# A change to a kernel

A Trainium2 kernel in raw Bass. Each change is traced through the code before it is run; then its result is given, and at the end why.

## The inputs

From the reference program:

~~~python
D_MODEL = 1024
BATCH = 1
SEQ = 256
DEPTH = 1
N_HEADS = 8
HEAD_DIM = 64
ATTN_WIDTH = N_HEADS * HEAD_DIM
KV_RANK = 128
IDX_HEADS = 8
IDX_DIM = 64
TOPK_MAX = 256
Q_BLOCK = 128
CHUNK = 128
GMLP_GROUPS = 4
GMLP_GROUP_DIM = 128
GMLP_WIDTH = GMLP_GROUPS * GMLP_GROUP_DIM
NUM_BUCKETS = 32
MAX_DISTANCE = 128
N_GROUPS = 4
EXPERTS_PER_GROUP = 8
N_EXPERTS = N_GROUPS * EXPERTS_PER_GROUP
TOP_K_INNER = 2
D_FF_EXPERT = 256
EPS = 1e-6
IN_SIZES = (ATTN_WIDTH, KV_RANK, IDX_HEADS * IDX_DIM, IDX_DIM, IDX_HEADS, GMLP_WIDTH, GMLP_WIDTH, D_MODEL, D_MODEL)
IN_COLS = ATTN_WIDTH + KV_RANK + IDX_HEADS * IDX_DIM + IDX_DIM + IDX_HEADS + 2 * GMLP_WIDTH + 2 * D_MODEL
DEPTH_2 = 2
D_RG = D_MODEL
RG_HEADS = 8
RG_HEAD_DIM = D_RG // RG_HEADS
D_ML = D_MODEL
ML_HEADS = 4
ML_HEAD_DIM = D_ML // ML_HEADS
D_MIX = D_RG + D_ML
D_IN = 2 * D_RG + 3 * D_ML
CONV_WIDTH = 4
RG_C = 8.0
ML_CHUNK = 128
_drawn_inputs = setup_inputs
def setup_inputs(seed=0):
    out = dict(first_inputs(seed))
    for name, value in second_inputs(seed + 1).items():
        if name != "x":
            out[name + "_2"] = value
    return out
def setup_inputs(seed=0):
    import zlib
    import numpy as np
    out = dict(_drawn_inputs(seed))
    spreads = {}
    factors = {'kv_norm_g': 4.859,
     'ln_v_g': 8.0,
     'ln_v_b': 8.0,
     'b_spatial': 8.0,
     'norm2_g': 3.461,
     'router_group_b': 3.947,
     'router_expert_b': 3.647,
     'final_norm_g': 5.505,
     'norm_g_2': 8.0,
     'rg_conv_b_2': 6.334,
     'rg_w_a_2': 3.06,
     'rg_b_a_2': 8.0,
     'rg_b_x_2': 8.0,
     'ml_conv_b_2': 8.0,
     'ml_w_if_2': 8.0,
     'ml_norm_g_2': 8.0,
     'final_g_2': 2.854}
    for name, (base, spread) in spreads.items():
        noise = np.random.default_rng([zlib.crc32(name.encode()), seed]).standard_normal(out[name].shape)
        drawn = base * np.exp(spread * noise) if base else spread * noise
        out[name] = __import__('jax').numpy.asarray(drawn.astype(out[name].dtype))
    for name, factor in factors.items():
        out[name] = (out[name] * factor).astype(out[name].dtype)
    return out
~~~

## The kernel

This version passes the check below. Parts that the changes do not touch are left out, as marked.

~~~python
from contextlib import ExitStack
import numpy as np
import concourse.bass as bass
from concourse import mybir
F32 = mybir.dt.float32
ALU = mybir.AluOpType
ACT = mybir.ActivationFunctionType
AX = mybir.AxisListType
P = 128
T = 256
TT = T // P
D = 1024
KB = D // P
HEADS, HD = 8, 64
RANK = 128
TOPK = min(256, T // 4)
BUCKETS = 32
GROUPS, GDIM = 4, 128
EG, EPG = 4, 8
EXPERTS = EG * EPG
FF = 256
EPS = 1e-6
LAYERS = 2
MLH, MLD = 4, 256
TAPS = 4
PAD = TAPS - 1
XW = T + 4
VW = MLD + 1
CW = 256
RING = 6
SLOTS = 64
PAIRS = EXPERTS // 2
BIG = 1e30
MASKED, TAKEN = -1e38, -3e38
SCALE = HD ** -0.5
IDX_SCALE = (8 ** -0.5) * (64 ** -0.5)
C_Q, C_CKV, C_QI, C_KI, C_WI, C_U, C_V, C_GA, C_GB = 0, 512, 640, 1152, 1216, 1224, 1736, 2248, 3272
V_NORM, V_ADA, V_RCW, V_MCW, V_RCB, V_BA, V_BX, V_LAM = 0, 8, 32, 64, 96, 104, 112, 120
OUT_ORDER = ((0, 0), (0, 1), (1, 0), (1, 1), (0, 2), (1, 2), (0, 3), (1, 3))
LOG1P = [1.0 / k for k in (17, 15, 13, 11, 9, 7, 5, 3)]
class Banks:
    def __init__(self, banks, done, free):
        self.banks, self.done, self.free = banks, done, free
        self.put, self.got, self.names = 0, 0, {}
    def acquire(self, pe, name=None):
        n = self.put
        self.put += 1
        self.names[name] = n + 1
        if n >= len(self.banks):
            pe.wait_ge(self.free, n + 1 - len(self.banks))
        return self.banks[n % len(self.banks)]
    def take(self, eng):
        n = self.got
        self.got += 1
        eng.wait_ge(self.done, n + 1)
        return self.banks[n % len(self.banks)]
    def upto(self, name):
        return self.names[name]
    def bank(self, n):
        return self.banks[(n - 1) % len(self.banks)]
class Chain:
    def __init__(self, eng, sem):
        self.eng, self.sem, self.count = eng, sem, {}
    def skip(self, sem, n):
        self.count[sem.name] = self.count.get(sem.name, 0) + n
    def __call__(self, ins, sem=None):
        sem = sem or self.sem
        n = self.count.get(sem.name, 0) + 1
        self.count[sem.name] = n
        ins.then_inc(sem, 1)
        self.eng.wait_ge(sem, n)
def build(nc, a, out):
    with ExitStack() as ctx:
        def sb(name, shape):
            return ctx.enter_context(nc.sbuf_tensor(name, shape, F32))
        def sem(name):
            return ctx.enter_context(nc.semaphore(name))
        psum = [ctx.enter_context(nc.psum_tensor(f"bank{i}", [P, 512], F32)) for i in range(8)]
        ring = [sb(f"ring{i}", [P, KB * CW]) for i in range(RING)]
# ... lines 80 to 82 left out
        rxp = sb("rxp", [P, KB * XW])
# ... lines 84 to 106 left out
        csil = sb("csil", [P, KB])
        adac = sb("adac", [P, LAYERS, 3 * KB])
        allone = sb("allone", [P, P])
# ... lines 110 to 120 left out
        most = ctx.enter_context(nc.sbuf_tensor("most", [P, 1], mybir.dt.int32))
# ... lines 122 to 169 left out
        ye = z1[:, 0:D]
        combT = s7[:, 0:512].rearrange("p (q t) -> p q t", q=2)
        pick = mxp[:, 512:1024].rearrange("p (q t s) -> p q t s", q=2, t=TT)
        pickw = mxp[:, 1024:1536].rearrange("p (q t s) -> p q t s", q=2, t=TT)
        slotno = mxp[:, 1536:1536 + SLOTS]
        upto = rxp[:, 512:512 + P]
        csil32 = rxp[:, 896:896 + KB * 32].rearrange("p (k n) -> p k n", k=KB)
        quarters = rxp[:, 1152:1152 + CW]
        every32 = rxp[:, 1408:1409]
        key = rxp[:, 768:768 + TT * EXPERTS].rearrange("p (t e) -> p t e", t=TT)
        member = rxp[:, 832:832 + TT * EXPERTS].rearrange("p (t e) -> p t e", t=TT)
        norm2 = oth_t[:, 1024:2048]
        gfin = gateB
        rxv = rxp[:, :].rearrange("p (b t) -> p b t", b=KB)
        mxv = mxp[:, :].rearrange("p (b t) -> p b t", b=KB)
        def v8(s):
            return s[:, 0:2048].rearrange("p (b t) -> p b t", b=KB)
# ... lines 187 to 205 left out
        relscr = nc.dram_tensor("rel_scratch", (HEADS, 512), F32)
        relscr_ap = relscr.ap() if hasattr(relscr, "ap") else relscr
        diag = bass.AP(relscr_ap.tensor, 0, [[1, P], [512, HEADS], [1, T]])
        def bcast(ap, n):
            return bass.AP(ap.tensor, ap.offset, [[0, P], [1, n]])
        def r8(ap):
            return ap.rearrange("(k p) -> k p", p=P)
        A = Banks(psum[0:4], sem("a_done"), sem("a_free"))
        B = Banks(psum[4:8], sem("b_done"), sem("b_free"))
        slot_full = [sem(f"slot_full{i}") for i in range(RING)]
        chunk_used = sem("chunk_used")
        s_act, s_dve, s_pool = sem("act_step"), sem("dve_step"), sem("pool_step")
        S = {n: sem(n) for n in (
# ... lines 219 to 223 left out
            "gate_done", "down_done", "down_out", "gfin_loaded", "x_stored", "mod_ready", "conv_ready", "rg_gate", "rg_root_wanted",
            "rg_root", "mconv_ready", "mtanh_ready", "mc_ready", "pads_ready", "lf_wanted", "lf_ready",
            "row_wanted", "row_ready", "kw_ready", "hh_ready", "hq_ready",
            "layer_done", "sp_wanted", "sp_ready", "csil_wanted", "csil_tanh", "hT_ready", "ln_loaded",
            "norm2_loaded", "routed", "most_ready", "slots_ready", "gather_done", "gather_ready", "combT_done",
            "combT_ready", "ye_ready", "mixed", "heT_done", "heT_ready", "down_half",
            "rg_done", "oth_ready", "ckv_ready", "xg_ready", "zm_ready", "ident_ready", "ws_loaded")}
        def cols_of(w, c, n=CW):
            return w[:, c:c + n].rearrange("(k p) c -> p k c", p=P)
        w_in = a["w_in"][0]
        chunks = []
        def add(*parts):
            chunks.append(parts)
        full = lambda t: t[:, :].rearrange("p (k c) -> p k c", k=KB)
        def colpart(lo, n):
            return lambda t: full(t)[:, :, lo:lo + n]
        add((colpart(0, 128), cols_of(w_in, C_CKV, 128)), (colpart(128, 64), cols_of(w_in, C_KI, 64)),
            (colpart(192, 64), cols_of(w_in, C_KI, 64)))
        ada_left = [(l, j) for l in range(LAYERS) for j in range(3 * D // CW)]
        def add_ada(n=1):
            for _ in range(n):
                l, j = ada_left.pop(0)
                add((full, cols_of(a["w_ada_2"][l], j * CW)))
        for c in (C_Q, C_QI, C_U, C_V):
            for j in range(2):
                add((full, cols_of(w_in, c + j * CW)))
                add_ada()
        for c in (C_GA, C_GB):
            for j in range(4):
# ... lines 253 to 266 left out
        def addt(*parts):
            tail.append(parts)
# ... lines 269 to 291 left out
        fill_value, filled = [], [0] * RING
# ... lines 293 to 295 left out
        chunk_free = []
        @block.tensor
        def _(pe):
            state = {"n": 0, "free": 0, "ada": 0}
            def chunk(k=None):
                n = state["n"]
                state["n"] += 1
                pe.wait_ge(slot_full[n % RING], fill_value[n])
                return ring[n % RING]
            def tr(dst, src, k=P):
                return pe.transpose(dst, src, ident[0:k, 0:k])
            def transpose_x(ready, tag):
                pe.wait_ge(S["xn_ready"], ready)
                for kb in range(KB):
                    b = B.acquire(pe, f"hT{tag}{kb}")
                    for tt in range(TT):
                        m = tr(b[:, tt * P:(tt + 1) * P], xn[:, tt, kb * P:(kb + 1) * P])
                    m.then_inc(B.done, 1)
            def projT(w, m, rhs, pool, name=None, nk=KB, k0=0):
                b = pool.acquire(pe, name)
                for kb in range(nk):
                    mm = pe.matmul(b[:, 0:T], w[:, (k0 + kb) * CW + m * P:(k0 + kb) * CW + (m + 1) * P], rhs[:, kb, :],
                                   start=(kb == 0), stop=(kb == nk - 1))
                mm.then_inc(pool.done, 1)
                return mm
            def used(pool=A, mm=None):
                if mm is None:
                    chunk_free.append((pool.done, pool.put))
                else:
                    state["free"] += 1
                    mm.then_inc(chunk_used, 1)
                    chunk_free.append((chunk_used, state["free"]))
            def ada_columns():
                n = state["ada"] - 1
                pe.wait_ge(A.free, A.upto(f"ada{n}"))
                b = A.acquire(pe, f"adac{n}")
                for m in range(2):
                    mm = pe.matmul(b[:, m:m + 1], quarters[:, m * P:(m + 1) * P], every32, start=True, stop=True)
                mm.then_inc(A.done, 1)
            def ada_job():
                n = state["ada"]
                state["ada"] += 1
                if n:
                    state["ada"] = n
                    ada_columns()
                    state["ada"] = n + 1
                else:
                    pe.wait_ge(S["csil_ready"], 1)
                w = full(chunk())
                b = A.acquire(pe, f"ada{n}")
                for k in range(2):
                    for quarter in range(4):
                        kb = 2 * quarter + k
                        mm = pe.matmul(b[32 * quarter:32 * (quarter + 1), 0:CW], csil32[:, kb, :], w[:, kb, :],
                                       start=(k == 0), stop=(k == 1))
                mm.then_inc(A.done, 1)
                used()
            pe.wait_ge(S["ident_ready"], 1)
            pe.wait_ge(S["rows_loaded"], 16 * 4)
            b = B.acquire(pe, "colA")
            tr(b[:, 0:25], rowsA[0:25, :], 25).then_inc(B.done, 1)
            transpose_x(1, "A")
            pe.wait_ge(B.free, B.upto("hTA7"))
# ... lines 359 to 381 left out
            b = B.acquire(pe, "relrow")
            pe.matmul(b[0:HEADS, :], relw, reltab, start=True, stop=True).then_inc(B.done, 1)
            pe.wait_ge(S["const_ready"], 1)
            for name in ("q", "qi"):
# ... lines 386 to 392 left out
            for tt in range(TT):
                ns = (tt + 1) * P
                for h in range(HEADS):
                    o = (h % 2) * 64
                    b = A.acquire(pe, f"idx{tt}{h}")
                    pe.matmul(b[:, 0:ns], qiT[o:o + 64, h // 2, tt * P:(tt + 1) * P], kiT[o:o + 64, 0:ns],
                              start=True, stop=True).then_inc(A.done, 1)
            pe.wait_ge(S["ckv_ready"], 1)
            b = B.acquire(pe, "cT")
            for tt in range(TT):
# ... lines 403 to 406 left out
            for m in range(4):
                b = A.acquire(pe, f"K{m}")
                pe.matmul(b[:, 0:T], wuk[:, m * P:(m + 1) * P], cT, start=True, stop=True).then_inc(A.done, 1)
            for tt in range(TT):
                b = A.acquire(pe, f"V{tt}")
                pe.matmul(b[:, :], cT[:, tt * P:(tt + 1) * P], wuv, start=True, stop=True).then_inc(A.done, 1)
            for j in range(2):
                w = chunk()
# ... lines 415 to 435 left out
            def gate_job():
                if not gate_jobs:
                    return
                j, m = gate_jobs.pop(0)
                if m == 0:
                    gst["w"] = chunk()
                projT(gst["w"], m, hT, A, f"g{2 * j + m}")
                if m == 1:
                    used()
                    ada_job()
            for h in range(HEADS + 1):
                gate_job()
                if h < HEADS:
                    o = (h % 2) * 64
                    for tt in range(TT):
# ... lines 451 to 455 left out
                        pe.matmul(b[:, 0:ns], qT[o:o + 64, h // 2, tt * P:(tt + 1) * P], kvT[o:o + 64, h // 2, 0:ns],
                                  start=False, stop=True).then_inc(B.done, 1)
                gate_job()
                if h >= 1:
# ... lines 460 to 511 left out
            NR = EG + EXPERTS
            for tt in range(TT):
                for kb in range(KB):
                    pe.matmul(b[:, tt * NR:(tt + 1) * NR], hT[:, kb, tt * P:(tt + 1) * P], rt_w[:, kb, :],
                              start=(kb == 0), stop=False)
                mm = pe.matmul(b[:, tt * NR:(tt + 1) * NR], ones[0:1, :], rt_b[0:1, :], start=False, stop=True)
            mm.then_inc(B.done, 1)
            for _ in range(4):
                ada_job()
            ada_columns()
            pe.wait_ge(S["routed"], 1)
            b = B.acquire(pe, "rank")
            pe.matmul(b[:, 0:EXPERTS], upto, member[:, 0, :], start=True, stop=True)
            pe.matmul(b[:, EXPERTS:2 * EXPERTS], upto, member[:, 1, :], start=True, stop=False)
            pe.matmul(b[:, EXPERTS:2 * EXPERTS], allone[:, :], member[:, 0, :], start=False, stop=True)
            for tt in range(TT):
# ... lines 528 to 534 left out
            def of_pair(p, k):
                n0 = E0 + k
                return n0 % RING, p * 16 + fill_value[n0]
            def loaded(w):
                pe.wait_ge(slot_full[w[0]], w[1])
                return ring[w[0]]
            def gather(p, q, first=False):
# ... lines 542 to 554 left out
            def gate_up_own(p):
                pe.wait_ge(S["gather_ready"], p * 2 + 2)
                for c, done in ((0, S["gate_done"]), (1, S["gu_done"])):
                    wt = [full(loaded(of_pair(p, 2 * c + par))) for par in range(2)]
                    for kb in range(KB):
                        for par in range(2):
                            half = slice(par * SLOTS, (par + 1) * SLOTS)
                            mm = pe.matmul(psum[3][half, c * FF:(c + 1) * FF], hgT[:, kb, half], wt[par][:, kb, :],
                                           start=(kb == 0), stop=(kb == KB - 1))
                            if kb == KB - 1:
                                mm.then_inc(done, 1)
# ... lines 566 to 578 left out
            def turn(p):
                pe.wait_ge(S["he_ready"], p + 1)
                for k in range(2):
                    mm = tr(psum[3][:, k * P:(k + 1) * P], he[:, k * P:(k + 1) * P])
                mm.then_inc(S["heT_done"], 1)
            def mix(p, q):
                pe.wait_ge(S["ye_ready"], p * 2 + 2)
                pe.wait_ge(S["combT_ready"], p + 1)
                for r in range(4):
                    if not isinstance(p, int) or 4 * p + r >= 2:
                        pe.wait_ge(S["down_out"], p * 8 + (2 * r - 2))
                    pe.matmul(psum[(7, 4)[r % 2]][:, :], combT[:, q, (r // 2) * P:(r // 2 + 1) * P],
                              ye[:, (r % 2) * 512:(r % 2 + 1) * 512], start=True, stop=True) \
                        .then_inc(S["mixed"], 1)
            def pair(p, q):
                gate_up_own(p)
                if not isinstance(p, int) or p >= 1:
                    mix(p - 1, 1 - q)
                turn(p)
                if not isinstance(p, int) or p + 1 < PAIRS:
                    gather(p + 1, 1 - q)
                down_own(p)
# ... lines 601 to 643 left out
            for l in range(LAYERS):
# ... lines 645 to 669 left out
                def out_gate(j):
                    w = full(chunk())
                    for tt in range(TT):
                        b = A.acquire(pe, f"mo{l}{j}{tt}")
                        for kb in range(KB):
                            mm = pe.matmul(b[:, 0:CW], hT[:, kb, tt * P:(tt + 1) * P], w[:, kb, :],
                                           start=(kb == 0), stop=(kb == KB - 1))
                        mm.then_inc(A.done, 1)
                    used()
# ... lines 679 to 682 left out
                def headT(w, src, name):
                    for h in range(MLH):
                        b = A.acquire(pe, f"{name}{l}{h}")
                        for m in range(2):
                            for k in range(2):
                                mm = pe.matmul(b[:, m * T:(m + 1) * T], w[:, 2 * h + k, m * P:(m + 1) * P],
                                               src(2 * h + k), start=(k == 0), stop=(k == 1))
                        mm.then_inc(A.done, 1)
# ... lines 691 to 735 left out
                def z_job():
                    m = z_left.pop(0)
                    if m % 2 == 0:
                        zst["w"] = chunk()
                    projT(zst["w"], m % 2, hT, A, f"mz{l}{m}")
                    if m % 2:
                        used()
# ... lines 743 to 749 left out
                for c in range(TT):
                    for h in range(MLH):
                        b = A.acquire(pe, f"E{l}{c}{h}")
                        pe.matmul(b[:, 0:P], rows[:, 3, c * P:(c + 1) * P], sel4[:, h, :], start=True, stop=False)
                        pe.matmul(b[:, 0:P], sel4[:, h, :], rows[:, 5, c * P:(c + 1) * P], start=False, stop=False)
                        pe.matmul(b[:, 0:P], ident[:, :], later[:, :], start=False, stop=True).then_inc(A.done, 1)
                        b = B.acquire(pe, f"St{l}{c}{h}")
                        for k in range(2):
# ... lines 758 to 772 left out
                    if c == 0:
                        pe.wait_ge(S["kw_ready"], MLH * (l + 1))
                        pe.wait_ge(S["rg_done"], l + 1)
                        for h in range(MLH):
                            for k in range(2):
                                b = A.acquire(pe, f"C{l}{h}{k}")
                                pe.matmul(b[:, 0:VW], knat[:, h, k * P:(k + 1) * P], vaug[:, 0, h, :],
                                          start=True, stop=True).then_inc(A.done, 1)
                        pe.wait_ge(A.free, A.upto(f"C{l}31"))
                assert not z_left
# ... lines 783 to 808 left out
        def _(sp):
            sp.dma_start(x[:, 0, :], a["x"][0, 0:P, :]).then_inc(S["x_loaded"], 16)
            sp.dma_start(x[:, 1, :], a["x"][0, P:T, :]).then_inc(S["x_loaded"], 16)
            def load_layer_rows():
                for l in range(LAYERS):
                    for row, src in ((V_NORM, r8(a["norm_g_2"][l])), (V_ADA, r8(a["b_ada_2"][l])),
                                     (V_RCW, a["rg_conv_w_2"][l].rearrange("j (k p) -> (j k) p", p=P)),
                                     (V_MCW, a["ml_conv_w_2"][l].rearrange("j (k p) -> (j k) p", p=P)),
                                     (V_RCB, r8(a["rg_conv_b_2"][l])), (V_BA, r8(a["rg_b_a_2"][l])),
                                     (V_BX, r8(a["rg_b_x_2"][l])), (V_LAM, r8(a["rg_lambda_2"][l]))):
                        sp.dma_start(rowsL[row:row + src.shape[0], l, :], src).then_inc(S["rowsL_loaded"], 16)
                    sp.dma_start(rowsM[0:8, l, :], r8(a["ml_conv_b_2"][l])).then_inc(S["rowsL_loaded"], 16)
                    sp.dma_start(rowsM[8:16, l, :], r8(a["ml_norm_g_2"][l])).then_inc(S["rowsL_loaded"], 16)
            def load(n, parts):
                if n >= RING:
                    sp.wait_ge(*chunk_free[n - RING])
                for dst, src in parts:
                    sp.dma_start(dst(ring[n % RING]), src).then_inc(slot_full[n % RING], 16)
            for n, parts in enumerate(chunks):
                load(n, parts)
                if n == 1:
                    load_layer_rows()
            def expert_part(e, kind):
                k = 2 if kind == "w_down" else KB
                return (lambda t: t[:, :].rearrange("p (k c) -> p k c", k=k),
                        a[kind][0, e].rearrange("(k p) c -> p k c", p=P))
# ... lines 835 to 838 left out
            with sp.Fori(1, PAIRS) as i:
                for k, (kind, used_sem, per_expert) in enumerate(kinds):
                    for par in range(2):
                        n0 = E0 + 2 * k + par
                        sp.wait_ge(used_sem, i * (2 * per_expert) + (par - 1) * per_expert)
                        dst, src = expert_part(i * 2 + par, kind)
                        sp.dma_start(dst(ring[n0 % RING]), src).then_inc(slot_full[n0 % RING], 16)
            for n, parts in enumerate(tail):
                load(L0 + n, parts)
            for tt in range(TT):
                sp.wait_ge(S["layer_done"], LAYERS + tt + 1)
                sp.dma_start(out[0, tt * P:(tt + 1) * P, :], xn[:, tt, :]).then_inc(S["x_stored"], 16)
            sp.wait_ge(S["x_stored"], 32)
        @block.scalar
        def _(act):
            step = Chain(act, s_act)
            f = act.activation
            def roots(n, view):
                act.wait_ge(S["root_wanted"], n)
                step(f(view, view, ACT.Sqrt), S["root_ready"])
            def sumsq():
                for tt in range(TT):
                    step(f(squares[:, tt, :], x[:, tt, :], ACT.Square, accum_out=small[:, tt:tt + 1]), S["ssq_ready"])
            def out_copy(dst, n, func=ACT.Copy, **k):
                b = A.take(act)
                step(f(dst, b[:, 0:n], func, **k), A.free)
            ada = {"n": 0}
            def ada_columns():
                l, j = divmod(ada["n"] - 1, 3 * D // CW)
                out_copy(adac[:, l, 2 * j:2 * j + 2], 2)
            def ada_job():
                if ada["n"]:
                    ada_columns()
                ada["n"] += 1
                out_copy(quarters, CW)
            for dst, src in ((rowsA[0:8, :], r8(a["norm1_g"][0])), (rowsA[8:16, :], r8(a["norm2_g"][0])),
                             (rowsA[16:17, :], a["kv_norm_g"]), (rowsA[17:25, :], r8(a["c_2"][0]))):
                act.dma_start(dst, src).then_inc(S["rows_loaded"], 16)
            act.dma_start(relw, a["rel_bias"]).then_inc(S["rel_loaded"], 16)
            act.dma_start(reltab, a["bucket_of_distance"]).then_inc(S["rel_loaded"], 16)
            act.wait_ge(S["x_loaded"], 32)
# ... lines 880 to 921 left out
            def gate_job():
                if gates:
                    t, m = gates.pop(0)
                    out_copy(t[:, m, :], T, ACT.Tanh, scale=0.5)
                    if m % 2:
                        ada_job()
# ... lines 928 to 952 left out
            roots(4, small[:, 2:4])
            act.wait_ge(S["exp_wanted"], 1)
            step(f(rt[:, 8:8 + TT * EG], rt[:, 8:8 + TT * EG], ACT.Exp), S["exp_ready"])
            ada_job()
            act.wait_ge(S["exp_wanted"], 2)
            step(f(rt[:, 32:32 + TT * EPG], rt[:, 32:32 + TT * EPG], ACT.Exp), S["exp_ready"])
            for _ in range(3):
                ada_job()
            ada_columns()
            act.wait_ge(S["most_ready"], 1)
            fullest = act.value_load(most[0:1, 0:1], min_val=0, max_val=T)
            def gathered(p, q):
                for hf in range(2):
                    act.wait_ge(S["gather_done"], p * 2 + (hf + 1))
                    f(hgT[:, 4 * hf:4 * hf + 4, :], psum[hf][:, :].rearrange("p (b s) -> p b s", b=4), ACT.Copy) \
                        .then_inc(S["gather_ready"], 1)
                act.wait_ge(S["combT_done"], p + 1)
                f(combT[:, q, :], psum[2][:, 0:T], ACT.Copy).then_inc(S["combT_ready"], 1)
# ... lines 971 to 983 left out
            def gate_tanh(e, par):
                act.wait_ge(S["gu_done"], e + 1)
                if isinstance(e, int) and e < 2:
                    pass
                else:
                    act.wait_ge(S["he_ready"], e - 1)
                f(thg[:, par, :], psum[par][:, :], ACT.Tanh, scale=0.5).then_inc(S["tanh_gate"], 1)
# ... lines 991 to 1007 left out
            roots(5, small[:, 2:4])
            act.wait_ge(S["xg_ready"], 2)
            for tt in range(TT):
                step(f(squares[:, tt, :], xn[:, tt, :], ACT.Square, accum_out=small[:, 8 + tt:9 + tt]), S["ssq_ready"])
            roots(6, small[:, 10:12])
            for l in range(LAYERS):
                if l == 0:
                    act.wait_ge(S["xg_ready"], 2)
                else:
                    act.wait_ge(S["layer_done"], l)
# ... lines 1018 to 1029 left out
                for h in range(KB):
                    step(f(aa[:, h, :], thr[:, h, :], ACT.Exp, scale=n4[:, 1, h:h + 1], bias=n4[:, 1, h:h + 1]))
                    step(f(tl[:, h, :], thr[:, h, :], ACT.Tanh, scale=n4[:, 0, h:h + 1], bias=n4[:, 0, h:h + 1]),
                         S["rg_gate"])
                def silu_part(dst, th_dst, name):
                    for m in range(KB):
                        b = A.take(act)
                        step(f(dst[:, m, :], b[:, 0:T], ACT.Copy))
                        step(f(th_dst[:, m, :], b[:, 0:T], ACT.Tanh, scale=0.5), A.free)
# ... lines 1039 to 1048 left out
                def out_gate(j):
                    for tt in range(TT):
                        out_copy(oth[:, tt, j * CW:(j + 1) * CW], CW, ACT.Tanh, scale=0.5)
# ... lines 1052 to 1066 left out
                for hp in range(2):
                    b = A.take(act)
                    step(f(knat[:, 2 * hp:2 * hp + 2, :], b[:, :].rearrange("p (h c) -> p h c", h=2), ACT.Copy,
                           scale=MLD ** -0.5), A.free)
                act.wait_ge(S["rg_done"], l + 1)
                for h in range(MLH):
                    b = A.take(act)
# ... lines 1074 to 1080 left out
                def z_job():
                    m = z_left.pop(0)
                    b = A.take(act)
                    step(f(zm[:, m, :], b[:, 0:T], ACT.Copy))
                    if m >= 2:
                        act.wait_ge(S["zm_ready"], l * KB + m - 1)
                    step(f(zth[m % 2], b[:, 0:T], ACT.Tanh, scale=0.5), A.free)
                act.wait_ge(S["row_wanted"], l + 1)
# ... lines 1089 to 1093 left out
                for c in range(TT):
# ... lines 1095 to 1110 left out
                    if c == 0:
                        for h in range(MLH):
                            for k in range(2):
                                out_copy(caug[:, h, k, :], VW)
                act.wait_ge(S["zm_ready"], (l + 1) * KB)
                step.skip(A.free, 8)
                A.got += 8
# ... lines 1118 to 1122 left out
                roots(7 + 2 * l, small[:, 24:32])
            act.wait_ge(S["layer_done"], LAYERS)
            sumsq()
            roots(6 + 2 * LAYERS, small[:, 2:4])
        @block.vector
        def _(v):
            step = Chain(v, s_dve)
            tsc, stt, tten = v.tensor_scalar, v.scalar_tensor_tensor, v.tensor_tensor
            roots_n = {"n": 0, "ssq": 0}
            def rstd(dst, src, scale):
                roots_n["n"] += 1
                step(tsc(dst, src, scale, EPS, ALU.mult, ALU.add), S["root_wanted"])
                v.wait_ge(S["root_ready"], roots_n["n"])
                step(v.reciprocal(dst, dst))
            def norm_x():
                roots_n["ssq"] += 2
                v.wait_ge(S["ssq_ready"], roots_n["ssq"])
                rstd(small[:, 2:4], small[:, 0:2], 1.0 / D)
            def take_hT(scale, shift=None):
                for kb in range(KB):
                    b = B.take(v)
                    if shift is None:
                        step(tsc(hT[:, kb, :], b[:, 0:T], scale[:, kb:kb + 1], None, ALU.mult), B.free)
                    else:
                        step(tsc(hT[:, kb, :], b[:, 0:T], scale[:, kb:kb + 1], shift[:, kb:kb + 1], ALU.mult, ALU.add),
                             B.free)
            def log1p(dst, e, y, t):
                step(tsc(t, e, 2.0, None, ALU.add))
                step(v.reciprocal(t, t))
                step(tten(y, e, t, ALU.mult))
                step(tten(t, y, y, ALU.mult))
                step(tsc(dst, t, LOG1P[0], None, ALU.mult))
                for c in LOG1P[1:]:
                    step(stt(dst, dst, c, t, ALU.add, ALU.mult))
                step(stt(dst, dst, 1.0, y, ALU.add, ALU.mult))
                step(tsc(dst, dst, 2.0, None, ALU.mult))
# ... lines 1159 to 1161 left out
                step(ins, S["xn_ready"]) if tt == 1 else step(ins)
            b = B.take(v)
            step(v.tensor_copy(colA[:, 0:25], b[:, 0:25]), B.free)
            take_hT(colA[:, 0:8])
            v.wait_ge(S["csil_tanh"], 1)
            step(stt(csil[:, :], csil[:, :], 1.0, colA[:, 17:25], ALU.add, ALU.mult))
            step(tsc(csil[:, :], csil[:, :], 0.5, None, ALU.mult))
            step(v.tensor_copy(csil32, csil[:, :].unsqueeze(2).broadcast_to([P, KB, 32])), S["csil_ready"])
            v.wait_ge(A.free, A.upto("ckv1"))
            rstd(small[:, 6:8], small[:, 4:6], 1.0 / RANK)
            for tt in range(TT):
                ins = tsc(ckv[:, tt, :], ckv[:, tt, :], small[:, 6 + tt:7 + tt], None, ALU.mult)
                step(ins, S["ckv_ready"]) if tt == 1 else step(ins)
            for l in range(LAYERS):
# ... lines 1176 to 1261 left out
            NR = EG + EXPERTS
            step(v.tensor_copy(logit[:, :, :], b[:, 0:TT * NR].rearrange("p (t n) -> p t n", t=TT)), B.free)
            v.wait_ge(S["const_ready"], 1)
            def each(t, n):
                return t.unsqueeze(2).broadcast_to([P, TT, n])
            def rt3(c, n):
                return rt[:, c:c + TT * n].rearrange("p (t n) -> p t n", t=TT)
# ... lines 1269 to 1272 left out
            def first_max(onehot, vals, n, t1):
                descs = desc[:, 0:n].unsqueeze(1).broadcast_to([P, TT, n])
                step(v.tensor_reduce(t1, vals, AX.X, ALU.max))
                step(tten(onehot, vals, each(t1, n), ALU.is_equal))
                step(tten(onehot, onehot, descs, ALU.mult))
                step(v.tensor_reduce(t1, onehot, AX.X, ALU.max))
                step(tten(onehot, descs, each(t1, n), ALU.is_equal))
# ... lines 1280 to 1312 left out
            def slots(p, q):
                if not isinstance(p, int) or p >= 2:
                    v.wait_ge(S["combT_done"], p - 1)
                for tt in range(TT):
                    for j in range(2):
                        e = p * 2 + j
                        es = slice(e, e + 1) if isinstance(e, int) else bass.ds(e, 1)
                        js = slice(j * SLOTS, (j + 1) * SLOTS)
                        tsc(pick[:, q, tt, js], slotno, key[:, tt, es], None, ALU.is_equal) \
                            .then_inc(S["slots_ready"], 1)
                        tsc(pickw[:, q, tt, js], slotno, key[:, tt, es], comb[:, tt, es], ALU.is_equal, ALU.mult) \
                            .then_inc(S["slots_ready"], 1)
            def act_own(p):
                v.wait_ge(S["tanh_gate"], p + 1)
                stt(sg[:, 0:FF], thgs, 1.0, psum[3][:, 0:FF], ALU.add, ALU.mult).then_inc(S["silu_ready"], 1)
                v.wait_ge(S["silu_ready"], p + 1)
                tten(he, psum[3][:, FF:2 * FF], sg[:, 0:FF], ALU.mult).then_inc(S["he_ready"], 1)
                v.wait_ge(S["he_ready"], p + 1)
            def mix_add(p):
                for r in range(4):
                    v.wait_ge(S["mixed"], p * 4 + (r + 1))
                    if r == 0 and not (isinstance(p, int) and p == 0):
                        v.wait_ge(S["down_out"], p * 8)
                    xs = x[:, r // 2, (r % 2) * 512:(r % 2 + 1) * 512]
                    tten(xs, psum[(7, 4)[r % 2]][:, :], xs, ALU.add).then_inc(S["down_out"], 2)
            def pair(p, q):
                act_own(p)
                if not isinstance(p, int) or p >= 1:
                    mix_add(p - 1)
                if not isinstance(p, int) or p + 2 < PAIRS:
                    slots(p + 2, q)
            def gu(e, par):
                v.wait_ge(S["tanh_gate"], e + 1)
                v.scalar_tensor_tensor(sg[:, :], thg[:, par, :], 1.0, psum[par][:, :], ALU.add, ALU.mult) \
                    .then_inc(S["silu_ready"], 1)
                v.wait_ge(S["silu_ready"], e + 1)
                v.tensor_tensor(heT[:, par, :, :], psum[2 + par][:, :].rearrange("p (b t) -> p b t", b=2),
                                sg[:, :].rearrange("p (b t) -> p b t", b=2), ALU.mult).then_inc(S["he_ready"], 1)
                v.wait_ge(S["he_ready"], e + 1)
            def down_add(e):
                for tt in range(TT):
                    for hf in range(2):
                        k = 2 * tt + hf
                        v.wait_ge(S["down_done"], e * 4 + (k + 1))
                        if k == 0 and not (isinstance(e, int) and e == 0):
                            v.wait_ge(S["down_out"], e * 4)
                        xs = x[:, tt, hf * 512:(hf + 1) * 512]
                        v.scalar_tensor_tensor(xs, psum[4 + k][:, :], comb[:, tt, bass.ds(e, 1)] if not isinstance(e, int)
                                               else comb[:, tt, e:e + 1], xs, ALU.mult, ALU.add) \
                            .then_inc(S["down_out"], 1)
# ... lines 1363 to 1374 left out
                def pair_all(p):
                    for par in range(2):
                        gu(p * 2 + par, par)
                    for par in range(2):
                        down_add(p * 2 + par)
                pair_all(0)
                with v.Fori(1, PAIRS) as i:
                    pair_all(i)
            v.wait_ge(S["down_out"], 4 * EXPERTS)
            def modulation(l):
                mod = adac[:, l, :]
                if l == 0:
                    v.wait_ge(A.free, A.upto("adac23"))
                step(tten(mod, mod, colL[:, l, V_ADA:V_ADA + 3 * KB], ALU.add))
                step(tten(gdiag, ident[:, :].unsqueeze(1).broadcast_to([P, KB, P]),
                          mod[:, 2 * KB:3 * KB].unsqueeze(2).broadcast_to([P, KB, P]), ALU.mult), S["cbc_ready"])
                step(stt(gs[:, :], mod[:, KB:2 * KB], 1.0, colL[:, l, V_NORM:V_NORM + KB], ALU.add, ALU.mult))
                step(tsc(n4[:, 0, :], lsp[:, l, :], 4.0, None, ALU.mult))
                step(tsc(n4[:, 1, :], lsp[:, l, :], -4.0, None, ALU.mult), S["mod_ready"])
# ... lines 1394 to 1408 left out
            for l in range(LAYERS):
# ... lines 1410 to 1416 left out
                take_hT(gs, mod)
                def conv(dst, src, wcol, bcol, m, signal):
                    step(tsc(dst[:, m, :], src[:, m, 0:T], wcol(0, m), bcol(m), ALU.mult, ALU.add))
                    for j in range(1, TAPS):
                        ins = stt(dst[:, m, :], src[:, m, j:j + T], wcol(j, m), dst[:, m, :], ALU.mult, ALU.add)
                        step(ins, signal) if j == TAPS - 1 else step(ins)
# ... lines 1423 to 1445 left out
                step(stt(thr[:, :, :], thr[:, :, :], 0.5, zr[:, :, :], ALU.mult, ALU.mult), S["rg_done"])
                v.wait_ge(S["gate_b_loaded"], 16 * 3 * LAYERS)
                b = B.take(v)
                for r in range(4):
# ... lines 1450 to 1473 left out
                def z_job():
                    m = z_left.pop(0)
                    v.wait_ge(A.free, A.upto(f"mz{l}{m}"))
                    step(stt(zm[:, m, :], zth[m % 2], 1.0, zm[:, m, :], ALU.add, ALU.mult), S["zm_ready"])
# ... lines 1478 to 1531 left out
        def _(g):
# ... lines 1533 to 1538 left out
            NR = EG + EXPERTS
# ... lines 1540 to 1545 left out
            g.dma_start(wuv, a["w_uv"][0].rearrange("r h d -> r (h d)")).then_inc(S["attn_loaded"], 16)
            g.dma_start(wsn, a["w_spatial"][0].rearrange("g i j -> i g j")).then_inc(S["ws_loaded"], 16)
            g.dma_start(lng, bcast(a["ln_v_g"][0], 512)) \
                .then_inc(S["ln_loaded"], 16)
# ... lines 1550 to 1553 left out
                                 base=1 - P, pattern=[[1, P]], channel_multiplier=1))
            step(g.memset(later[:, :], 0.0))
            step(g.affine_select(out=later[:, :], in_=later[:, :], compare_op=ALU.is_ge, fill=-BIG, base=0,
                                 pattern=[[1, P]], channel_multiplier=-1))
            step(g.memset(ones[:, :], 1.0))
            step(g.memset(allone[:, :], 1.0))
            step(g.memset(every32, 0.0))
            for quarter in range(4):
                step(g.memset(rxp[32 * quarter:32 * quarter + 1, 1408:1409], 1.0))
            step(g.memset(upto, 1.0))
            step(g.affine_select(out=upto, in_=upto, compare_op=ALU.is_ge, fill=0.0, base=0, pattern=[[1, P]],
                                 channel_multiplier=-1))
            step(g.memset(onesr[:, :], 1.0))
            step(g.memset(sel4[:, :, :], 0.0))
            step(g.affine_select(out=sel4[:, :, :], in_=sel4[:, :, :], compare_op=ALU.not_equal, fill=1.0, base=0,
# ... lines 1569 to 1572 left out
            g.dma_start(relscr_ap, relrow).then_inc(S["relrow_stored"], 16)
            g.wait_ge(S["relrow_stored"], 16)
            g.dma_start(biasT, diag).then_inc(S["bias_loaded"], 16)
            g.wait_ge(S["ws_loaded"], 16)
            step(g.affine_select(out=wsn, in_=wsn, compare_op=ALU.is_ge, fill=0.0, base=0,
                                 pattern=[[0, GROUPS], [-1, P]], channel_multiplier=1), S["ws_masked"])
            for tt in range(TT):
                ns = (tt + 1) * P
                g.wait_ge(S["relu_used"], (tt + 1) * HEADS)
                step(g.affine_select(out=idx[:, tt, 0:ns], in_=idx[:, tt, 0:ns], compare_op=ALU.is_ge, fill=MASKED,
                                     base=tt * P, pattern=[[-1, ns]], channel_multiplier=1), S["idx_masked"])
            for tt in range(TT):
                ns = (tt + 1) * P
                g.wait_ge(S["sel_ready"], tt + 1)
                step(g.affine_select(out=maskb[:, tt, 0:ns], in_=maskb[:, tt, 0:ns], compare_op=ALU.is_ge, fill=-BIG,
                                     base=tt * P, pattern=[[-1, ns]], channel_multiplier=1), S["mask_ready"])
            for l in range(LAYERS):
                g.dma_start(wif[:, l, :, :], a["ml_w_if_2"][l].rearrange("(k p) g -> p k g", p=P)) \
                    .then_inc(S["gate_b_loaded"], 16)
                for k in range(2):
                    g.dma_start(bif[:, l, k:k + 1], a["ml_b_if_2"][l, k * MLH:(k + 1) * MLH].rearrange("(h o) -> h o", o=1)) \
                        .then_inc(S["gate_b_loaded"], 16)
            g.wait_ge(S["vln_ready"], 1)
            g.dma_start(gfin[:, :], bcast(a["final_norm_g"], D)).then_inc(S["gfin_loaded"], 16)
            g.wait_ge(S["xg_ready"], 2)
            step(g.memset(rxv[:, :, 0:PAD], 0.0))
            step(g.memset(mxv[:, :, 0:PAD], 0.0))
            step(g.memset(vaug[:, :, :, MLD:VW], 1.0), S["pads_ready"])
            g.wait_ge(S["layer_done"], LAYERS)
            g.dma_start(gfin[:, :], bcast(a["final_g_2"], D)).then_inc(S["gfin_loaded"], 16)
def bucket_of_distance():
    n = np.maximum(T - 1 - np.arange(512), 0)
    exact = BUCKETS // 2
    nf = np.maximum(n, 1).astype(np.float32)
    large = exact + (np.log(nf / np.float32(exact)) / np.float32(np.log(128 / exact))
                     * np.float32(BUCKETS - exact)).astype(np.int32)
    bucket = np.where(n < exact, n, np.minimum(large, BUCKETS - 1))
    return (np.arange(BUCKETS)[:, None] == bucket[None, :]).astype(np.float32)
def kernel(**inputs):
# ... lines 1612 to 1615 left out
    for name, value in list(inputs.items()) + [("bucket_of_distance", bucket_of_distance())]:
        value = np.ascontiguousarray(value)
        arrays[f"in_{name}"] = value
        args[name] = nc.dram_tensor(f"in_{name}", value.shape, mybir.dt.from_np(value.dtype), kind="ExternalInput").ap()
    out = nc.dram_tensor("out", (1, T, D), F32, kind="ExternalOutput").ap()
# ... lines 1621 to 1624 left out
~~~

## The check

Each version is built for the chip and then run in the instruction-level simulator with its race detector on. The run must end, and the outputs must be finite and agree with the reference within bounds. A version can fail by a data race, a semaphore race, a deadlock, NaN or inf, wrong values, a read of memory that it has not written, or a refusal by the build. The simulator fills memory that was never written with NaN and refuses most reads of bytes that still belong to an earlier tile.

## Change 1, to the kernel above

~~~diff
--- before.py
+++ after.py
@@ -37,6 +37,7 @@
 C_Q, C_CKV, C_QI, C_KI, C_WI, C_U, C_V, C_GA, C_GB = 0, 512, 640, 1152, 1216, 1224, 1736, 2248, 3272
 V_NORM, V_ADA, V_RCW, V_MCW, V_RCB, V_BA, V_BX, V_LAM = 0, 8, 32, 64, 96, 104, 112, 120
 OUT_ORDER = ((0, 0), (0, 1), (1, 0), (1, 1), (0, 2), (1, 2), (0, 3), (1, 3))
+ADA_CHUNKS = LAYERS * 3 * D // CW
 LOG1P = [1.0 / k for k in (17, 15, 13, 11, 9, 7, 5, 3)]
 class Banks:
     def __init__(self, banks, done, free):
@@ -173,9 +174,7 @@
         pickw = mxp[:, 1024:1536].rearrange("p (q t s) -> p q t s", q=2, t=TT)
         slotno = mxp[:, 1536:1536 + SLOTS]
         upto = rxp[:, 512:512 + P]
-        csil32 = rxp[:, 896:896 + KB * 32].rearrange("p (k n) -> p k n", k=KB)
-        quarters = rxp[:, 1152:1152 + CW]
-        every32 = rxp[:, 1408:1409]
+        adasum = rxp[:, 896:896 + 2 * CW].rearrange("p (q c) -> p q c", q=2)
         key = rxp[:, 768:768 + TT * EXPERTS].rearrange("p (t e) -> p t e", t=TT)
         member = rxp[:, 832:832 + TT * EXPERTS].rearrange("p (t e) -> p t e", t=TT)
         norm2 = oth_t[:, 1024:2048]
@@ -227,7 +226,7 @@
             "layer_done", "sp_wanted", "sp_ready", "csil_wanted", "csil_tanh", "hT_ready", "ln_loaded",
             "norm2_loaded", "routed", "most_ready", "slots_ready", "gather_done", "gather_ready", "combT_done",
             "combT_ready", "ye_ready", "mixed", "heT_done", "heT_ready", "down_half",
-            "rg_done", "oth_ready", "ckv_ready", "xg_ready", "zm_ready", "ident_ready", "ws_loaded")}
+            "rg_done", "oth_ready", "ckv_ready", "xg_ready", "ada_summed", "zm_ready", "ident_ready", "ws_loaded")}
         def cols_of(w, c, n=CW):
             return w[:, c:c + n].rearrange("(k p) c -> p k c", p=P)
         w_in = a["w_in"][0]
@@ -239,10 +238,12 @@
             return lambda t: full(t)[:, :, lo:lo + n]
         add((colpart(0, 128), cols_of(w_in, C_CKV, 128)), (colpart(128, 64), cols_of(w_in, C_KI, 64)),
             (colpart(192, 64), cols_of(w_in, C_KI, 64)))
+        ada_chunks = []
         ada_left = [(l, j) for l in range(LAYERS) for j in range(3 * D // CW)]
         def add_ada(n=1):
             for _ in range(n):
                 l, j = ada_left.pop(0)
+                ada_chunks.append(len(chunks))
                 add((full, cols_of(a["w_ada_2"][l], j * CW)))
         for c in (C_Q, C_QI, C_U, C_V):
             for j in range(2):
@@ -325,31 +326,20 @@
                     state["free"] += 1
                     mm.then_inc(chunk_used, 1)
                     chunk_free.append((chunk_used, state["free"]))
-            def ada_columns():
-                n = state["ada"] - 1
-                pe.wait_ge(A.free, A.upto(f"ada{n}"))
-                b = A.acquire(pe, f"adac{n}")
-                for m in range(2):
-                    mm = pe.matmul(b[:, m:m + 1], quarters[:, m * P:(m + 1) * P], every32, start=True, stop=True)
-                mm.then_inc(A.done, 1)
             def ada_job():
                 n = state["ada"]
                 state["ada"] += 1
+                if n < ADA_CHUNKS:
+                    state["n"] += 1
+                    chunk_free.append((S["ada_summed"], n + 1))
                 if n:
-                    state["ada"] = n
-                    ada_columns()
-                    state["ada"] = n + 1
-                else:
-                    pe.wait_ge(S["csil_ready"], 1)
-                w = full(chunk())
-                b = A.acquire(pe, f"ada{n}")
-                for k in range(2):
-                    for quarter in range(4):
-                        kb = 2 * quarter + k
-                        mm = pe.matmul(b[32 * quarter:32 * (quarter + 1), 0:CW], csil32[:, kb, :], w[:, kb, :],
-                                       start=(k == 0), stop=(k == 1))
-                mm.then_inc(A.done, 1)
-                used()
+                    n -= 1
+                    pe.wait_ge(S["ada_summed"], n + 1)
+                    b = A.acquire(pe, f"ada{n}")
+                    for m in range(2):
+                        mm = pe.matmul(b[:, m:m + 1], adasum[:, n % 2, m * P:(m + 1) * P], allone[:, 0:1],
+                                       start=True, stop=True)
+                    mm.then_inc(A.done, 1)
             pe.wait_ge(S["ident_ready"], 1)
             pe.wait_ge(S["rows_loaded"], 16 * 4)
             b = B.acquire(pe, "colA")
@@ -518,7 +508,7 @@
             mm.then_inc(B.done, 1)
             for _ in range(4):
                 ada_job()
-            ada_columns()
+            ada_job()
             pe.wait_ge(S["routed"], 1)
             b = B.acquire(pe, "rank")
             pe.matmul(b[:, 0:EXPERTS], upto, member[:, 0, :], start=True, stop=True)
@@ -863,14 +853,12 @@
                 b = A.take(act)
                 step(f(dst, b[:, 0:n], func, **k), A.free)
             ada = {"n": 0}
-            def ada_columns():
-                l, j = divmod(ada["n"] - 1, 3 * D // CW)
-                out_copy(adac[:, l, 2 * j:2 * j + 2], 2)
             def ada_job():
-                if ada["n"]:
-                    ada_columns()
+                n = ada["n"] - 1
                 ada["n"] += 1
-                out_copy(quarters, CW)
+                if n >= 0:
+                    l, j = divmod(n, 3 * D // CW)
+                    out_copy(adac[:, l, 2 * j:2 * j + 2], 2)
             for dst, src in ((rowsA[0:8, :], r8(a["norm1_g"][0])), (rowsA[8:16, :], r8(a["norm2_g"][0])),
                              (rowsA[16:17, :], a["kv_norm_g"]), (rowsA[17:25, :], r8(a["c_2"][0]))):
                 act.dma_start(dst, src).then_inc(S["rows_loaded"], 16)
@@ -956,9 +944,8 @@
             ada_job()
             act.wait_ge(S["exp_wanted"], 2)
             step(f(rt[:, 32:32 + TT * EPG], rt[:, 32:32 + TT * EPG], ACT.Exp), S["exp_ready"])
-            for _ in range(3):
+            for _ in range(4):
                 ada_job()
-            ada_columns()
             act.wait_ge(S["most_ready"], 1)
             fullest = act.value_load(most[0:1, 0:1], min_val=0, max_val=T)
             def gathered(p, q):
@@ -1165,8 +1152,7 @@
             take_hT(colA[:, 0:8])
             v.wait_ge(S["csil_tanh"], 1)
             step(stt(csil[:, :], csil[:, :], 1.0, colA[:, 17:25], ALU.add, ALU.mult))
-            step(tsc(csil[:, :], csil[:, :], 0.5, None, ALU.mult))
-            step(v.tensor_copy(csil32, csil[:, :].unsqueeze(2).broadcast_to([P, KB, 32])), S["csil_ready"])
+            step(tsc(csil[:, :], csil[:, :], 0.5, None, ALU.mult), S["csil_ready"])
             v.wait_ge(A.free, A.upto("ckv1"))
             rstd(small[:, 6:8], small[:, 4:6], 1.0 / RANK)
             for tt in range(TT):
@@ -1384,7 +1370,7 @@
             def modulation(l):
                 mod = adac[:, l, :]
                 if l == 0:
-                    v.wait_ge(A.free, A.upto("adac23"))
+                    v.wait_ge(A.free, A.upto(f"ada{ADA_CHUNKS - 1}"))
                 step(tten(mod, mod, colL[:, l, V_ADA:V_ADA + 3 * KB], ALU.add))
                 step(tten(gdiag, ident[:, :].unsqueeze(1).broadcast_to([P, KB, P]),
                           mod[:, 2 * KB:3 * KB].unsqueeze(2).broadcast_to([P, KB, P]), ALU.mult), S["cbc_ready"])
@@ -1557,9 +1543,6 @@
                                  pattern=[[1, P]], channel_multiplier=-1))
             step(g.memset(ones[:, :], 1.0))
             step(g.memset(allone[:, :], 1.0))
-            step(g.memset(every32, 0.0))
-            for quarter in range(4):
-                step(g.memset(rxp[32 * quarter:32 * quarter + 1, 1408:1409], 1.0))
             step(g.memset(upto, 1.0))
             step(g.affine_select(out=upto, in_=upto, compare_op=ALU.is_ge, fill=0.0, base=0, pattern=[[1, P]],
                                  channel_multiplier=-1))
@@ -1576,11 +1559,30 @@
             g.wait_ge(S["ws_loaded"], 16)
             step(g.affine_select(out=wsn, in_=wsn, compare_op=ALU.is_ge, fill=0.0, base=0,
                                  pattern=[[0, GROUPS], [-1, P]], channel_multiplier=1), S["ws_masked"])
+            ada = {"n": 0}
+            def ada_sums(count):
+                for n in range(ada["n"], ada["n"] + count):
+                    c = ada_chunks[n]
+                    g.wait_ge(slot_full[c % RING], fill_value[c])
+                    if n >= 2:
+                        g.wait_ge(A.done, A.upto(f"ada{n - 2}"))
+                    w = full(ring[c % RING])
+                    for kb in range(KB):
+                        dst = adasum[:, n % 2, :]
+                        if kb == 0:
+                            step(g.tensor_scalar(dst, w[:, kb, :], csil[:, 0:1], None, ALU.mult))
+                        else:
+                            ins = g.scalar_tensor_tensor(dst, w[:, kb, :], csil[:, kb:kb + 1], dst, ALU.mult, ALU.add)
+                            step(ins, S["ada_summed"] if kb == KB - 1 else None)
+                ada["n"] += count
+            g.wait_ge(S["csil_ready"], 1)
+            ada_sums(4)
             for tt in range(TT):
                 ns = (tt + 1) * P
                 g.wait_ge(S["relu_used"], (tt + 1) * HEADS)
                 step(g.affine_select(out=idx[:, tt, 0:ns], in_=idx[:, tt, 0:ns], compare_op=ALU.is_ge, fill=MASKED,
                                      base=tt * P, pattern=[[-1, ns]], channel_multiplier=1), S["idx_masked"])
+            ada_sums(1)
             for tt in range(TT):
                 ns = (tt + 1) * P
                 g.wait_ge(S["sel_ready"], tt + 1)
@@ -1594,6 +1596,7 @@
                         .then_inc(S["gate_b_loaded"], 16)
             g.wait_ge(S["vln_ready"], 1)
             g.dma_start(gfin[:, :], bcast(a["final_norm_g"], D)).then_inc(S["gfin_loaded"], 16)
+            ada_sums(ADA_CHUNKS - ada["n"])
             g.wait_ge(S["xg_ready"], 2)
             step(g.memset(rxv[:, :, 0:PAD], 0.0))
             step(g.memset(mxv[:, :, 0:PAD], 0.0))
~~~

### Trace

1. The diff, hunk by hunk.
- `ADA_CHUNKS` = 2*3*1024/256 = 24.
- `csil32`, `quarters` and `every32` go; `adasum` takes `rxp` columns 896 to 1408.
- Semaphore `ada_summed` is added.
- `ada_chunks` records the chunk number of each modulation chunk.
- TensorE `ada_job`: no weight matmul; it reserves a chunk, waits for `ada_summed`, and does two one-column matmuls into an A bank.
- The closing `ada_columns()` becomes a 25th `ada_job()`.
- ScalarE: one `out_copy` of 2 columns per job from the second on; three late jobs plus columns become four jobs.
- VectorE: `csil_ready` moves to the multiply by 0.5; the modulation wait is renamed to `ada23`.
- GpSimd: the `every32` memsets go; `ada_sums` runs 4, 1 and then the rest.

2. Space and bytes. `rxp` holds 8*260 = 2080 columns. `adasum` is 2*256 = 512 columns, 896 to 1407, inside what the three removed views held. `member` ends at 832+64 = 896 and `upto` at 640. Nothing printed overlaps it except `rxv`, which views all of `rxp`. The later memset of `rxv` pads follows `ada_sums` on the same engine and waits for `xg_ready`.

3. Operands. `adasum`, ring slots and `csil` are SBUF, so GpSimd touches no PSUM. The scalar `csil[:, kb:kb+1]` is [128,1]. The matmul has lhsT [128,128], rhs `allone[:, 0:1]` [128,1] and output [128,1]. With `m` = 0 and 1 the two matmuls fill disjoint columns, each with `start=True`, and nothing accumulates between them. `allone` is written by a GpSimd memset earlier in the same queue, with a Chain wait, and `ada_summed` follows it. All bytes have a writer.

4. Values. For partition p the sum over kb of `csil[p,kb]*w[p,kb,c]` is formed, and the matmul with ones sums the partitions. This is the same product as before. Each of the eight GpSimd steps waits for its predecessor through `step`, so the in-place `dst` is ordered.

5. Does `Chain` count correctly across two semaphores? Steps 0 to 6 raise `s_pool`; step 7 raises `ada_summed` once per chunk and waits for it. GpSimd alone raises `ada_summed`, so after sum n it reads n+1.

6. Reuse of `adasum` halves. Sum n writes half n%2 and waits `A.done >= A.upto("ada{n-2}")`. Sum 2 thus follows the matmul pair that read sum 0. `A.upto` is defined because the TensorE body is traced first. Ordered.

7. Reuse of ring slots. `chunk_free` gets `(ada_summed, n+1)` at the place of the modulation chunk, and SP waits for that before refilling. The read by GpSimd follows `slot_full`. Ordered.

8. Chunk numbers, from `add`: 0 is ckv/ki; q0 1, ada0 2; q1 3, ada1 4; qi0 5, ada2 6; qi1 7, ada3 8; u0 9, ada4 10; u1 11, ada5 12; v0 13, ada6 14; v1 15, ada7 16. TensorE takes chunks by a counter, `state["n"] += 1`, both in `chunk()` and in `ada_job`. So job k must stand between the neighbouring projections in TensorE's program: job 6 after the `chunk()` that takes v0 and before the one that takes v1. This holds although lines 415 to 435 are left out.

9. What job n asks for: `if n: n -= 1; pe.wait_ge(S["ada_summed"], n + 1)`, that is `ada_summed >= n` for the original n. Job 0 asks nothing, job 1 asks 1, job 3 asks 3, job 4 asks 4, job 5 asks 5, job 6 asks 6, job 24 asks 24.

10. Does GpSimd keep up with the first jobs? `ada_sums(4)` comes after `csil_ready`. Sum 0 needs chunk 2, loaded without a wait. Sum 2 needs chunk 6, which waits for chunk 0's release, and `ada0`, done in job 1, which needs only sum 0. Sum 3 needs chunk 8, which waits for `ada_summed >= 1`, and `ada1` from job 2. Jobs 0 to 3 then proceed, the value is 4, and the idx matmuls follow on TensorE.

11. Next on GpSimd: `g.wait_ge(S["relu_used"], (tt + 1) * HEADS)`, 8 then 16, fed by the idx matmuls, which stand after job 3. Then `ada_sums(1)`: sum 4 needs chunk 10, which waits for chunk 4's release (`ada_summed >= 2`), and `ada2` from job 3. The value becomes 5. Jobs 4 and 5 beside u0 and u1 pass.

12. Who raises `ada_summed` to 6? GpSimd's program after `ada_sums(1)` is printed whole: the `sel_ready` waits and masks, the `wif` and `bif` DMAs, `g.wait_ge(S["vln_ready"], 1)`, the `gfin` DMA, and only then `ada_sums(ADA_CHUNKS - ada["n"])`. Sum 5 therefore stands behind `vln_ready`.

13. What does `vln_ready` need? Its increment is in a left-out line. Its name, and the `gfin` load into `gateB` that it guards, point to the layer norm of v with the 512-wide `ln_v_g`. That norm needs all 512 columns of v, hence both v0 and v1. The v1 matmuls stand after job 6 on TensorE (step 8), and job 6 waits for `ada_summed >= 6`.

14. The cycle: TensorE at job 6 waits for sum 5; GpSimd waits at `vln_ready` before sum 5; `vln_ready` waits for v1's projection; v1 stands after job 6 on TensorE. Could another engine break it? Only GpSimd raises `ada_summed`, and its queue is in program order. By the Trainium skill page on hangs, an unsatisfiable set of semaphore waits is a kernel-level hang. The old code had no such tie, since TensorE did these products itself.

15. The tail count, for completeness: 24 reserving jobs and a 25th reach `ada23`; ScalarE's 25 calls yield 24 copies with `n` 0 to 23. The modulation wait matches.

16. Weighing. Bytes, operands, slot reuse and values close. The cycle of steps 12 to 14 does not depend on timing and is met at the v projection, before any output. It rests on `vln_ready` being raised after all of v, an unseen line that its use supports strongly. The forecast is a hang.

Verdict before the run: it deadlocks (chance of passing: 7 in 100).

### Result

The version was refused by the build.

~~~text
ValueError: I-7572: Engine Pool is invalid for TensorScalarPtr instruction. Must be DVE. A scalar_tensor_tensor runs only on the Vector engine (DVE), and the compiler refuses the program. Use nc.vector.scalar_tensor_tensor
  line 1624, in kernel: build(nc, args, out)
  line 1517, in build: @block.gpsimd
  line 1579, in _: ada_sums(4)
  line 1575, in ada_sums: ins = g.scalar_tensor_tensor(dst, w[:, kb, :], csil[:, kb:kb + 1], dst, ALU.mult, ALU.add)
~~~

## Trying a fix

The message names line 1575, the `g.scalar_tensor_tensor` in `ada_sums`, reached from `ada_sums(4)` at 1579: that form is refused on Pool and must run on DVE. At `kb` 0 only `g.tensor_scalar` was issued, and it was accepted; `kb` 1 is the first refused call. The change set this off by moving the accumulation to GpSimd. A repair that keeps the sums on GpSimd must supply multiply and add as separate Pool instructions. The product can overwrite its own ring columns, since SP refills the slot only after `ada_summed`; no further space is needed. Steps 12 to 14 also describe a likely cycle: sum 5 stands behind `vln_ready`, while job 6 needs it. The remaining sums must precede that wait; only the `gfin` load needs `vln_ready`. No other printed Pool call uses the refused form.

~~~diff
--- before.py
+++ after.py
@@ -1573,5 +1573,7 @@
                             step(g.tensor_scalar(dst, w[:, kb, :], csil[:, 0:1], None, ALU.mult))
                         else:
-                            ins = g.scalar_tensor_tensor(dst, w[:, kb, :], csil[:, kb:kb + 1], dst, ALU.mult, ALU.add)
+                            part = w[:, kb, :]
+                            step(g.tensor_scalar(part, part, csil[:, kb:kb + 1], None, ALU.mult))
+                            ins = g.tensor_tensor(dst, dst, part, ALU.add)
                             step(ins, S["ada_summed"] if kb == KB - 1 else None)
                 ada["n"] += count
@@ -1595,7 +1597,7 @@
                     g.dma_start(bif[:, l, k:k + 1], a["ml_b_if_2"][l, k * MLH:(k + 1) * MLH].rearrange("(h o) -> h o", o=1)) \
                         .then_inc(S["gate_b_loaded"], 16)
+            ada_sums(ADA_CHUNKS - ada["n"])
             g.wait_ge(S["vln_ready"], 1)
             g.dma_start(gfin[:, :], bcast(a["final_norm_g"], D)).then_inc(S["gfin_loaded"], 16)
-            ada_sums(ADA_CHUNKS - ada["n"])
             g.wait_ge(S["xg_ready"], 2)
             step(g.memset(rxv[:, :, 0:PAD], 0.0))
~~~

Both Pool forms now used are plain ones, each followed by its own `step` wait, and `ada_summed` still rises once per chunk, after the last add. The in-place product is ordered before SP's refill. With the sums ahead of `vln_ready`, job 6 is no longer tied to the layer norm. The remaining risk is unseen order: `sel_ready` may itself need a later job, or something left out may need `gfin` before the last sum. A pass is likelier than not. Chance of passing: 77 in 100.

The patched version passed the check.

The run confirms that the build accepts the separate multiply and add on Pool; the patch cures the refusal and keeps the sums on GpSimd. The reorder was not tested alone and guesses at left-out lines, so the cycle is unproven. "The remaining sums must precede that wait" says more than the printed code shows: job 6 asks for six sums, five of which already stood before the wait, and whether `vln_ready` needs any beyond the sixth depends on left-out lines. The first `gfin` load now stands behind all 24 sums. The patched version was not run on a chip.

## Why change 1 failed

The rule that decides the case comes from the message: a `scalar_tensor_tensor` is an instruction of the Vector engine alone, wherever its operands lie. The build applies it when the instruction is issued, so no wait and no address enters into the refusal. Before the change these products were matmuls on TensorE, and every printed use of the form stood on `v`, so the rule was never met.

On a chip. The build refuses this version, so no program exists and nothing reaches a chip.

The trace in hindsight. Step 3 went wrong. It was to check operands and wrote "`adasum`, ring slots and `csil` are SBUF, so GpSimd touches no PSUM". That checks the memory and the [128,1] scalar, and never asks whether GpSimd accepts `scalar_tensor_tensor`. The printed code hints at it: every `scalar_tensor_tensor` or `stt` shown before the change is on `v`, while GpSimd's printed compute is memsets and `affine_select`. That is a hint, not proof; the rule itself comes from the message. Step 4 then took all eight operations as runnable.

Steps 12 to 14 trace a tie between `ada_sums` and `vln_ready`. The count of 5 sums ahead of that wait is right, and job 6 does ask for 6. The patched version has all 24 ahead of it, so that tie is absent there. The deadlock remains likely and not run, because a build refusal comes before any execution. Step 16 ranked it first for want of the legality check, and its "Bytes, operands, slot reuse and values close" is false for the operations, as step 3 was.

To carry over. When a change moves arithmetic to another engine, check each instruction form against that engine before tracing semaphores: here `scalar_tensor_tensor` is refused on GpSimd although its operands all lie in SBUF.
